# A change to a kernel

A Trainium2 kernel in Tile. Each change is traced through the code before it is run; then its result is given, and at the end why.

## The inputs

From the reference program:

~~~python
D_MODEL = 1024
BATCH = 1
SEQ = 256
DEPTH = 2
M_HEADS = 4
M_QK_DIM = 128
M_V_DIM = 256
M_QK_WIDTH = M_HEADS * M_QK_DIM
M_V_WIDTH = M_HEADS * M_V_DIM
M_CHUNK = 64
CONV_K = 4
A_Q_HEADS = 16
A_KV_HEADS = 4
A_HEAD_DIM = 64
A_GROUP = A_Q_HEADS // A_KV_HEADS
A_Q_WIDTH = A_Q_HEADS * A_HEAD_DIM
A_KV_WIDTH = A_KV_HEADS * A_HEAD_DIM
WINDOW = 128
N_BUCKETS = 32
MAX_DISTANCE = 128
D_FF = 4 * D_MODEL
EPS = 1e-6
IN_SIZES = (2 * M_QK_WIDTH, M_V_WIDTH, M_V_WIDTH, M_HEADS, M_HEADS,
            A_Q_WIDTH, A_KV_WIDTH, A_KV_WIDTH, D_MODEL, D_MODEL)
N_IN = sum(IN_SIZES)
DEPTH_2 = 1
HEAD_DIM = 64
N_HEADS_MOBA = 8
N_HEADS_SB = 8
W_MOBA = N_HEADS_MOBA * HEAD_DIM
W_SB = N_HEADS_SB * HEAD_DIM
MOBA_BLOCK = 256
MOBA_TOPK = 3
Q_CHUNK = 128
PEER_HEADS = 8
PEER_NKEYS = 128
PEER_N_EXPERTS = PEER_NKEYS * PEER_NKEYS
PEER_QDIM = 256
PEER_HALF = PEER_QDIM // 2
PEER_TOPK = 16
PEER_TOK_CHUNK = 128
RMS_EPS = 1e-6
IN_WIDTH = sum(IN_SPLITS)
_drawn_inputs = setup_inputs
def setup_inputs(seed=0):
    out = dict(first_inputs(seed))
    for name, value in second_inputs(seed + 1).items():
        if name != "x":
            out[name + "_2"] = value
    return out
def setup_inputs(seed=0):
    import zlib
    import numpy as np
    out = dict(_drawn_inputs(seed))
    spreads = {}
    factors = {'conv_b': 3.53,
     'b_igate': 64.0,
     'attn_sinks': 3.911,
     'norm1_g_2': 3.935,
     'norm2_g_2': 17.102,
     'final_norm_g_2': 27.971}
    for name, (base, spread) in spreads.items():
        noise = np.random.default_rng([zlib.crc32(name.encode()), seed]).standard_normal(out[name].shape)
        drawn = base * np.exp(spread * noise) if base else spread * noise
        out[name] = __import__('jax').numpy.asarray(drawn.astype(out[name].dtype))
    for name, factor in factors.items():
        out[name] = (out[name] * factor).astype(out[name].dtype)
    return out
~~~

## The kernel

This version passes the check below. Parts that the changes do not touch are left out, as marked.

~~~python
import math
from collections import deque
import numpy as np
import concourse.bass as bass
import concourse.tile as tile
from concourse import mybir
F32 = mybir.dt.float32
F32R = mybir.dt.float32r
F16 = mybir.dt.float16
U32 = mybir.dt.uint32
AF = mybir.ActivationFunctionType
OP = mybir.AluOpType
PSUM = bass.MemoryType.PSUM
D = 1024
T = 256
KT = 8
EPS = 1e-6
NEG = -1e30
BW = 15
PR = (1.25, 1.65, 1.6, 1.5)
PZ = 2
GI = 3
LOOK, LAG, HI, LO, RAW = 4, 1, 6, 5, 3
FIRST, PIECE = 4, 512
NC = 32
NS, NA, NX, NB = 52, 60, 84, 96
KB = 0.61
GS = 2.0 ** 15
PK_G = 0
PK_CW = 56
PK_CB = PK_CW + 64
PK_BG = PK_CB + 16
PK_SK = PK_BG + 4
PK_WG = PK_SK + 32
PK_N = PK_WG + 320
C_ID = 0
C_IO = 128
C_TRI = 256
C_CM = 384
C_ZM = 640
C_OH = 1024
C_ON = 1408
C_N = 1792
Q_HEADS = [(j, 4 + j) if j < 4 else (4 + j, 8 + j) for j in range(8)]
# ... lines 45 to 95 left out
def lay_out(inp):
# ... lines 97 to 101 left out
    def tk(w, j):
        k = w.shape[0] // 128
        n = 16 // k
        b = w[:, j * n * 128:(j + 1) * n * 128].reshape(k, 128, n, 128)
        return b.transpose(1, 2, 0, 3).reshape(128, 2048)
    def mk(w, c0, nc, k0):
        nk = 2048 // nc
        b = w[k0 * 128:(k0 + nk) * 128, c0:c0 + nc].reshape(nk, 128, nc)
        return b.transpose(1, 0, 2).reshape(128, 2048)
    order = plan()
    wst = np.empty((len(order), 128, 2048), np.float32)
    waq = [f["w_in"][l][:, offs["aq"] + aqcols] for l in range(2)]
    wba = [f["w_branch_a"][l][aqcols] for l in range(2)]
# ... lines 115 to 152 left out
    def colv(a):
        return a.reshape(-1, 128).T
# ... lines 155 to 202 left out
class Weights:
    def __init__(self, nc, pool, wst, order):
        self.nc, self.pool, self.wst, self.order = nc, pool, wst, order
        self.raw, self.his, self.halves = {}, {}, {}
        self.loaded = self.split = self.done = self.used = 0
    def load(self):
        if self.loaded < len(self.order):
            t = self.pool.tile([128, 2048], F32, name="raw", tag="raw", bufs=RAW)
            n = 1024 if self.loaded < FIRST else 2048
            for o in range(0, 2048, n):
                self.nc.sync.dma_start(t[:, o:o + n], self.wst[self.loaded][:, o:o + n])
            self.raw[self.loaded] = t
            self.loaded += 1
    def load_first(self, between):
        t = self.pool.tile([128, 2048], F32, name="raw", tag="raw", bufs=RAW)
        self.nc.sync.dma_start(t[:, :1024], self.wst[0][:, :1024])
        between()
        self.nc.sync.dma_start(t[:, 1024:], self.wst[0][:, 1024:])
        self.raw[0] = t
        self.loaded = 1
    def pieces(self, i):
        n = 1024 if i >= FIRST else PIECE
        return [slice(j, j + n) for j in range(0, 1024, n)]
    def first(self):
        p, h = divmod(self.split, 2)
        while self.loaded <= p:
            self.load()
        hi = self.pool.tile([128, 1024], F32R, name="whi", tag="whi", bufs=HI)
        for s in self.pieces(self.split):
            self.nc.scalar.copy(hi[:, s], self.raw[p][:, h * 1024:(h + 1) * 1024][:, s])
        self.his[self.split] = hi
        self.split += 1
    def second(self):
        p, h = divmod(self.done, 2)
        hi = self.his.pop(self.done)
        lo = self.pool.tile([128, 1024], F32R, name="wlo", tag="wlo", bufs=LO)
        for s in self.pieces(self.done):
            self.nc.vector.tensor_sub(lo[:, s], self.raw[p][:, h * 1024:(h + 1) * 1024][:, s], hi[:, s].bitcast(F32))
        self.halves[self.done] = (hi, lo)
        self.done += 1
        if h == 1:
            del self.raw[p]
            self.load()
    def pump(self, upto):
        n = 2 * len(self.order)
        while self.split < min(upto, n) or self.done < min(upto - LAG, n):
            if self.split < min(upto, n) and self.split <= self.done + LAG:
                self.first()
            else:
                self.second()
    def get(self, nm):
        assert self.order[self.used // 2][0] == nm, (self.order[self.used // 2], nm)
        self.pump(self.used + 1 + LOOK)
        r = self.halves.pop(self.used)
        self.used += 1
        return r
    def get_all(self, nm, n):
        self.pump(self.used + 2 + LOOK)
        r = [self.halves.pop(self.used + i) for i in range(n)]
        self.used += n
        assert self.order[(self.used - 1) // 2][0] == nm
        return r
def body(tc, wst, xt, pk_d, cst_d, alibi_d, mg_d, fg_d, sk_d, rb_d, out):
    nc = tc.nc
    with tc.tile_pool(name="main", bufs=1) as sp, tc.tile_pool(name="wk", bufs=1) as wk, \
            tc.tile_pool(name="ws", bufs=1) as wp, tc.tile_pool(name="ps", bufs=1, space=PSUM) as ps, \
            tc.tile_pool(name="dr", bufs=1, space=bass.MemoryType.DRAM) as dr, tc.manual_schedule():
        pools = {}
        def slot(tag, dt=F32, n=2048):
            return pools["at"].tile([128, n], dt, name=tag, tag=tag)
        ws = Weights(nc, wp, wst, plan())
        mm, act, dve = nc.tensor.matmul, nc.scalar.activation, nc.vector
        def bank(tag, n):
            return ps.tile([128, 512], F32, name=tag, tag=tag, bufs=n)
        def mmb():
            return bank("mm", 3)
        def acb():
            return bank("ac", 4)
        def sdb():
            return bank("sd", 1)
        def v3(t, a, b, off=0):
            return t[:, off:off + a * b].rearrange("p (a b) -> p a b", a=a)
        def cat(o, n):
            return pools["cst"][:, o - 256:o - 256 + n]
        def r8(tag):
            return v3(slot(tag, F32R), 8, T)
        XR = sp.tile([128, NB - NX, T], F32, name="X")
        X = XR[:, :8]
        nc.scalar.preload_act_table_set("exp_and_others")
        ws.load_first(lambda: [nc.sync.dma_start(X[:, 2 * j:2 * j + 2], v3(xt, 2, T, off=512 * j)) for j in range(4)])
        pk = wk.tile([128, PK_N], F32, name="pk")
        nc.scalar.dma_start(pk[:, :PK_CW], pk_d[:, :PK_CW])
        cst = wk.tile([128, 256], F32, name="cst")
# ... lines 296 to 301 left out
        ones = wk.tile([128, 256], F32, name="ones")
# ... lines 303 to 306 left out
        mhalf = wk.tile([128, 2], F32, name="mhalf")
        dve.memset(mhalf, -0.5)
        lanes = [deque(), deque(), deque()]
        clock = [0, 0.0, 1.0, 0.0, 1.0]
        pending = []
        def advance(lane):
            while lane:
                try:
                    next(lane[0])
                    return
                except StopIteration:
                    lane.popleft()
        def tick():
            clock[1] += clock[2]
            while clock[1] >= 1:
                clock[1] -= 1
                clock[0] ^= 1
                advance(lanes[clock[0]])
            clock[3] += clock[4]
            while clock[3] >= 1:
                clock[3] -= 1
                advance(lanes[2])
        def weave(gens, budget):
            gens, left = deque(gens), budget
            while gens:
                g = gens.popleft()
                try:
                    left -= next(g)
                except StopIteration:
                    continue
                gens.append(g)
                if left <= 0:
                    left += budget
                    yield
        def table_act(t, func):
            act(t, t, func)
            clock[1] -= PZ
        def idle(n):
            for _ in range(n):
                yield
        def start(gens, rate):
            clock[2] = rate
            for i, g in enumerate(gens):
                lanes[i % 2].append(g)
            return gens
        def finish(gens):
            while any(g.gi_frame is not None for g in gens):
                for lane in lanes:
                    advance(lane)
        def drain(which=(0, 1, 2)):
            while any(lanes[i] for i in which):
                for i in which:
                    advance(lanes[i])
        def flush(n=99):
            while pending and n:
                pending.pop(0)()
                n -= 1
        def three(out_ap, hi, lo, ah, al, first, last):
            mm(out_ap, hi, ah, start=first, stop=False, skip_group_check=True)
            mm(out_ap, hi, al, start=False, stop=False, skip_group_check=True)
            mm(out_ap, lo, ah, start=False, stop=last, skip_group_check=True)
        def prod_t(nm, act_parts, done, n, nk=KT, outer=(), k2=False, mid=None, keep=False, more=False):
            if k2:
                ah, al = [{k: t[:, k // 2, k % 2] for k in range(nk)} for t in act_parts]
            else:
                ah, al = [{k: t[:, k] for k in range(nk)} for t in act_parts]
            def step(p, b, w, k, o):
                s = slice(o * 128, o * 128 + 128)
                three(p[:, b * T:b * T + T], w[0][:, s], w[1][:, s], ah[k], al[k], k == 0 and b == 0, k == nk - 1)
            def first(k):
                if k % 2:
                    flush(1)
            for j in range(n):
                p = acb() if (mid or more) and j > 1 - more else mmb()
                if nk == KT and j in outer:
                    w = ws.get_all(nm, 2)
                    for k in range(nk):
                        for b in range(2):
                            step(p, b, w[b], k, k)
                        first(k)
                        if k % 2 and k < 7:
                            tick()
                elif nk == KT:
                    for b in range(2):
                        w = ws.get(nm)
                        for k in range(nk):
                            step(p, b, w, k, k)
                            first(k)
                            if k == 3 or (k == 7 and b == 0):
                                tick()
                else:
                    w = ws.get(nm)
                    for b in range(2):
                        for k in range(nk):
                            step(p, b, w, k, b * nk + k)
                            first(k)
                        if b == 0:
                            tick()
                if j == 0 and mid:
                    nop = [lambda: None]
                    pending.extend(nop * mid[2] + [mid[0]] + nop * mid[3] + [mid[1]])
                pending.append(lambda j=j, p=p: done(j, p))
                tick()
            if not keep:
                flush()
        def prod_m(nm, act_parts, done, n, nc_):
            ah, al = act_parts
            kh = 1024 // nc_
            for j in range(n):
                p = [mmb(), mmb()]
                for h in range(KT // kh):
                    hi, lo = ws.get(nm)
                    for t in range(2):
                        o = p[t][:, :nc_]
                        for kk in range(kh):
                            k = h * kh + kk
                            s = slice(kk * nc_, (kk + 1) * nc_)
                            a, b = ah[:, k, t * 128:t * 128 + 128], al[:, k, t * 128:t * 128 + 128]
                            mm(o, a, hi[:, s], start=k == 0, stop=False)
                            mm(o, a, lo[:, s], start=False, stop=False)
                            mm(o, b, hi[:, s], start=False, stop=k == KT - 1)
                        if h == 0 and t == 0:
                            flush()
                        if h < KT // kh - 1 or t == 0:
                            tick()
                pending.append(lambda j=j, p=p: done(j, p))
                tick()
            flush()
        def parts(hi, lo, src):
            nc.scalar.copy(hi, src)
            dve.tensor_sub(lo, src, hi.bitcast(F32))
        def b2(t):
            return t[:, None, :].to_broadcast([128, 2, T])
        H = [sp.tile([128, 8, T], F32R, name=n) for n in ("Hh", "Hl")]
        acc = XR[:, 8:10].rearrange("p a b -> p (a b)")
        Rb, Rb8 = XR[:, 10], XR[:, 11]
        rt = wk.tile([128, 2], F32, name="rt")
        gff = wk.tile([128, 8], F32, name="gff")
        def exp_ln():
            nc.scalar.preload_act_table_set("natural_log_exp_and_others")
        def gain(i):
            return pk[:, PK_G + 8 * i:PK_G + 8 * i + 8]
        def sum_sq(a, g=None):
            sq = None
            for j in range(4):
                new = wk.tile([128, 512], F32, name="sq", bufs=2) if j else a
                if g is None:
                    act(v3(new, 2, T), X[:, 2 * j:2 * j + 2], AF.Square)
                else:
# ... lines 456 to 465 left out
        def norm_pair(j, g):
            for k in (2 * j, 2 * j + 1):
                act(H[0][:, k], X[:, k], AF.Identity, scale=g[:, k:k + 1])
            for k in (2 * j, 2 * j + 1):
                dve.scalar_tensor_tensor(H[1][:, k], X[:, k], g[:, k:k + 1], H[0][:, k].bitcast(F32),
                                         op0=OP.mult, op1=OP.subtract)
        sums = []
        def norm_sums(*later, now=True, ahead=LOOK):
            if ahead is not None:
                ws.pump(ws.used + 2 + ahead)
            later = list(later)
            if now:
                for _ in sum_sq(acc):
                    pass
            else:
                later[:0] = [(acc, None)]
            sums[:] = [sum_sq(a, g) for a, g in later]
            lanes[2].extend(sums)
        def token_sums(*accs):
            p = sdb()
            for i, a in enumerate(accs):
                for t in range(2):
                    mm(p[:, 2 * i + t:2 * i + t + 1], a[:, t * 128:t * 128 + 128], ones[:, :1], start=True, stop=True,
                       skip_group_check=True)
            return p
        def over_tokens(p, o, r):
            for t in range(2):
                mm(p[:, o + t * 128:o + t * 128 + 128], r[:, t:t + 1].to_broadcast([128, 128]), ident, start=True,
                   stop=True, skip_group_check=True)
        def rsqrt(a):
            nc.gpsimd.tensor_tensor(a, a, mhalf[:, :a.shape[1]], op=OP.pow)
        def rsqrt_mean(out, sums, n=D):
            dve.tensor_scalar(out, sums, 1.0 / n, EPS, op0=OP.mult, op1=OP.add)
            rsqrt(out)
        def mean_a():
            finish(sums)
            rsqrt_mean(rt, token_sums(acc)[:, :2])
        def mean_b():
            p = sdb()
            over_tokens(p, 0, rt)
            dve.tensor_copy(Rb, p[:, :T])
            act(Rb8, p[:, :T], AF.Copy, scale=0.125)
        mean_r = (mean_a, mean_b, 6, 3)
        mean_0 = (mean_a, mean_b, 9, 4)
        def mean_r2(acc2):
            r1 = wk.tile([128, 4], F32, name="r1")
            def a():
                finish(sums)
                p = token_sums(acc, acc2)
                rsqrt_mean(r1[:, :2], p[:, :2])
                dve.tensor_tensor(rt, p[:, 2:4], r1[:, :2], op=OP.mult)
                dve.tensor_tensor(rt, rt, r1[:, :2], op=OP.mult)
                rsqrt_mean(rt, rt)
                dve.tensor_mul(rt, rt, r1[:, :2])
            def b():
# ... lines 521 to 525 left out
                r1b = pools["at"].tile([128, T], F32, name="r1b", tag="junk")
                dve.tensor_copy(r1b, p[:, T:])
                def rest():
                    for k in range(KT):
                        dve.scalar_tensor_tensor(X[:, k], X[:, k], gain(6)[:, k:k + 1], r1b, op0=OP.mult, op1=OP.mult)
                        if k % 2:
                            yield
                lanes[2].append(rest())
            return a, b, 11, 5
        BT = []
        def bias_load():
            BT.extend(v3(slot(f"BT{i}"), 8, T) for i in range(2))
            rb = wk.tile([32, 16], F32, name="rb")
            nc.sync.dma_start(rb, rb_d)
            oh, row = [pools["at"].tile([128, 768], F32, name="oh", tag="L", bufs=2) for _ in range(2)]
            nc.sync.dma_start(oh, cst_d[:, C_OH:])
            return rb, oh, row[:16, :384]
        def bias_table(rb, oh, row):
# ... lines 544 to 548 left out
            d = dr.tile([16, n, 384], F32, name="toep")
            nc.gpsimd.dma_start(d, row[:, None, :].to_broadcast([16, n, 384]))
            for i in range(2):
                for a in range(0, 128, n):
                    src = bass.AP(tensor=d.tensor, offset=d.offset + 8 * i * n * 384 + 127 - a,
                                  ap=[[383, n], [n * 384, 8], [1, 256]])
                    nc.gpsimd.dma_start(BT[i][a:a + n], src)
            yield
        OW = ((0, 128), (128, 256))
        def scores(j, Q, K, kblk, stick):
            p = [acb(), acb()]
            rows = [slice(64 * e, 64 * e + 64) for e in range(2)]
            if stick:
                for e, r in enumerate(rows):
                    mm(p[e][:, :T], K[r, kblk, :128], Q[r, j], start=True, stop=True)
                for e, r in enumerate(rows):
                    mm(p[e][:, T:384], K[r, kblk, 128:], Q[r, j, 128:], start=True, stop=True, skip_group_check=True)
            else:
                for e, r in enumerate(rows):
                    mm(p[e][:, :128], Q[r, j, :128], K[r, kblk, :128], start=True, stop=True)
                for e, r in enumerate(rows):
                    mm(p[e][:, 128:384], Q[r, j, 128:], K[r, kblk], start=True, stop=True, skip_group_check=True)
            return p
        def values(j, P, V, vcol, Y):
            p = acb()
            rows = [slice(64 * e, 64 * e + 64) for e in range(2)]
            cols = [slice(vcol + 64 * e, vcol + 64 * e + 64) for e in range(2)]
            for e in range(2):
                mm(p[rows[e], :T], V[:, 0, cols[e]], P[:, e, :T], start=True, stop=False, skip_group_check=True)
            for e in range(2):
                mm(p[rows[e], 128:T], V[:, 1, cols[e]], P[:, e, T:], start=False, stop=True, skip_group_check=True)
            yield
            nc.scalar.copy(Y[0][:, j], p[:, :T])
            yield
            dve.tensor_sub(Y[1][:, j], p[:, :T], Y[0][:, j].bitcast(F32))
            yield
        def soft_pair(j, Q, K, V, kblk, bias, sink, Y):
            at = pools["at"]
            sm = at.tile([128, 5, 2, 2], F32, name="sm", bufs=2)
            p = scores(j, Q, K, kblk, False)
            yield
            L = at.tile([128, 2, 384], F32, name="L", bufs=2)
            for e in range(2):
                for b, (o, w) in enumerate(OW):
                    dve.tensor_tensor_reduce(L[:, e, o:o + w], p[e][:, o:o + w], bias(e)[:, 256 - w:], 1.0,
                                             NEG if sink is None else sink[:, e:e + 1], op0=OP.add, op1=OP.max,
                                             accum_out=sm[:, 0, e, b:b + 1])
            dve.tensor_scalar_mul(sm[:, 1], sm[:, 0], -1.0)
            yield
            for e in range(2):
                for b, (o, w) in enumerate(OW):
                    act(L[:, e, o:o + w], L[:, e, o:o + w], AF.Exp, bias=sm[:, 1, e, b:b + 1],
                        accum_out=sm[:, 2, e, b:b + 1])
                if sink is not None:
                    act(sm[:, 3, e], sm[:, 1, e], AF.Exp, bias=sink[:, e:e + 1])
                yield
            if sink is not None:
                dve.tensor_add(sm[:, 2], sm[:, 2], sm[:, 3])
            dve.reciprocal(sm[:, 4], sm[:, 2])
            for b, (o, w) in enumerate(OW):
                l = L[:, :, o:o + w]
                dve.tensor_tensor(l, l, sm[:, 4, :, b:b + 1].to_broadcast([128, 2, w]), op=OP.mult)
            yield
            p = [acb(), acb()]
            for e in range(2):
                for i in range(3):
                    nc.tensor.transpose(p[e][:, i * 128:i * 128 + 128], L[:, e, i * 128:i * 128 + 128], ident)
            yield
            for e in range(2):
                nc.scalar.copy(L[:, e], p[e][:, :384])
            yield
            yield from values(j, L, V, 128 * kblk, Y)
        def stick_pair(j, Q, K, V, s, sums, Y):
            p = scores(j, Q, K, j, True)
            yield
            z = pools["at"].tile([128, 2, 384], F32, name="L", bufs=2)
            for e in range(2):
                dve.tensor_tensor(z[:, e], p[e][:, :384], cat(C_ZM, 384), op=OP.add)
            dve.scalar_tensor_tensor(s, z, -1.0, z, op0=OP.mult, op1=OP.min)
            yield
            act(s, s, AF.Exp)
            act(s, s, AF.Ln, bias=1.0)
            yield
            dve.scalar_tensor_tensor(s, z, 0.0, s, op0=OP.max, op1=OP.add)
            yield
            tri, one, hl = sums
            nc.scalar.copy(hl[:, 0], s)
            yield
            dve.tensor_sub(hl[:, 1], s, hl[:, 0].bitcast(F32))
            yield
            pa, pb = [acb()[:, :2 * n].rearrange("p (e t) -> p e t", e=2) for n in (T, 128)]
            for i in range(2):
                mm(pa, tri, hl[:, i, :, :T], start=i == 0, stop=False, skip_group_check=True)
            for i in range(2):
                mm(pa[:, :, 128:], one, hl[:, i, :, T:], start=False, stop=i == 1, skip_group_check=True)
            for i in range(2):
                mm(pb, tri, hl[:, i, :, T:], start=i == 0, stop=i == 1, skip_group_check=True)
            yield
            dve.tensor_tensor(z[:, :, :T], z[:, :, :T], pa, op=OP.subtract)
            dve.tensor_tensor(z[:, :, T:], z[:, :, T:], pb, op=OP.subtract)
            yield
            act(z, z, AF.Exp)
            yield
            yield from values(j, z, V, 128 * j, Y)
        def mixer(l):
            CV, MQt, MV, MOt = slot("CV", n=8 * 259), slot("MQ"), slot("MV", n=8 * 257), slot("MO")
            MQ, MO = v3(MQt, 8, T), v3(MOt, 2, 1024)
            AQ, KV = v3(slot("AQ"), 8, T), slot("KV")
            GBt = slot("GB")
            GB = v3(GBt, 8, T)
            HA = (r8("HA"), r8("HB"))
            AK, AV = v3(KV, 2, T), v3(KV, 2, 256, off=512)
            MV4 = MV[:, :2 * 4 * 257].rearrange("p (t h c) -> p t h c", t=2, h=4)
            CVx = CV[:, :8 * 259].rearrange("p (a b) -> p a b", a=8)
            mgb = KV[:, 1024:2048]
            (nc.gpsimd if l else nc.sync).dma_start(mgb, bass.AP(tensor=mg_d.tensor, offset=mg_d.offset + l * D,
                                             ap=[[0, 128], [1, D]]))
            wg = [pools["at"].tile([128, 160], F32R, name=n, tag="hm", bufs=2) for n in ("wgh", "wgl")]
            def ev_scaled(dst, r):
                def f(j, p):
                    dve.tensor_tensor(dst[:, 2 * j:2 * j + 2], v3(p, 2, T), b2(r), op=OP.mult)
                return f
            if l == 0:
                lanes[2].append(bias_table(*bias))
            prod_t("aq", H, ev_scaled(AQ, Rb8), 4, outer=(0,) if l else (), mid=mean_r if l else mean_0)
            parts(wg[0], wg[1], pk[:, PK_WG + 160 * l:PK_WG + 160 * l + 160])
            prod_t("ak", H, ev_scaled(AK, Rb), 1)
            def ev_av(j, p):
                for t in range(2):
                    act(AV[:, t], p[t][:, :256], AF.Copy, scale=rt[:, t:t + 1])
            prod_m("av", H, ev_av, 1, 256)
            G = acc[:4].rearrange("p (a b) -> p a b", a=2)
# ... lines 681 to 689 left out
            acol = wk.tile([128, 2, 4], F32, name="acol")
            expm = wk.tile([128, 2, 4], F32, name="expm")
            nM = pools["at"].tile([4, T], F32, name="nM")
            nMd = dr.tile([4, T], F32, name="nMd", bufs=2)
            def gates():
                ig, F = G[:, 0], G[:, 1]
                ww = pools["at"].tile([128, 2, T], F32, name="ww", tag="hm", bufs=2)
# ... lines 697 to 714 left out
                yield
                p = sdb()
                for t in range(2):
                    s = slice(t * 128, t * 128 + 128)
                    nc.tensor.transpose(p[:, 4 * t:4 * t + 4], ig[:, s], ident[:4, :4])
                    nc.tensor.transpose(p[:, 8 + 4 * t:12 + 4 * t], w2[:, s], ident[:4, :4])
                dve.tensor_copy(acol, v3(p, 2, 4))
                act(expm, v3(p, 2, 4, off=8), AF.Exp)
                dve.scalar_tensor_tensor(expm, expm, EPS, expm, op0=OP.mult, op1=OP.mult)
                yield
            c = PK_SK + 16 * l
            exp_ln()
            swa = start([soft_pair(j, AQ, AK, AV, j // 4, lambda e, j=j: BT[j // 4][:, 2 * (j % 4) + e],
                                   pk[:, c + 2 * j:c + 2 * j + 2], HA) for j in range(8)], PR[0])
            dve.memset(CVx[:, :, :3], 0.0)
            def ev_mqk(j, p):
                dve.tensor_tensor(CVx[:, 2 * j:2 * j + 2, 3:], v3(p, 2, T), b2(Rb), op=OP.mult)
            def conv():
                for c in range(8):
                    w = pk[:, PK_CW + 32 * l + 4 * c:PK_CW + 32 * l + 4 * c + 4]
                    bcol = pk[:, PK_CB + 8 * l + c:PK_CB + 8 * l + c + 1]
                    act(MQ[:, c], CVx[:, c, 0:T], AF.Identity, scale=w[:, 0:1], bias=bcol)
                    for i in range(1, 4):
                        dve.scalar_tensor_tensor(MQ[:, c], CVx[:, c, i:i + T], w[:, i:i + 1], MQ[:, c],
                                                 op0=OP.mult, op1=OP.add)
# ... lines 740 to 744 left out
                yield
            lanes[2].append(gates())
            prod_t("mqk", H, ev_mqk, 4)
            lanes[2].append(conv())
            dve.memset(MV4[:, :, :, 256:257], 1.0)
            def ev_mv(j, p):
                for t in range(2):
                    act(MV4[:, t, 2 * j:2 * j + 2, :256], v3(p[t], 2, 256), AF.Copy, scale=rt[:, t:t + 1])
            prod_m("mv", H, ev_mv, 2, 512)
            def ev_mo(j, p):
                for t in range(2):
                    act(MO[:, t, 512 * j:512 * j + 512], p[t], AF.Copy, scale=rt[:, t:t + 1])
            prod_m("mo", H, ev_mo, 2, 512)
            table_act(MOt, AF.Sigmoid)
            exp_ln()
            HM = []
            def gated():
                for t in range(2):
                    dve.tensor_mul(MO[:, t], MO[:, t], mgb)
                    yield
                nc.gpsimd.dma_start(mgb, bass.AP(tensor=nMd.tensor, offset=nMd.offset, ap=[[0, 128], [1, 4 * T]]))
                yield from idle(GI)
                HM.extend(slot(tag, F32R).rearrange("p (h e t) -> p h e t", h=4, e=2) for tag in ("CV", "AQ"))
                start([mlstm(h) for h in range(4)], PR[3])
                yield
            def mlstm(h):
                kq, nm = acb(), mgb[:, h * T:h * T + T]
                q, k = MQ[:, h], MQ[:, 4 + h]
                mm(kq[:, :T], k[:, :128], q, start=True, stop=True)
                mm(kq[:, T:384], k[:, 128:], q[:, 128:], start=True, stop=True, skip_group_check=True)
                yield
                W = pools["at"].tile([128, 2, 384], F32, name="L", bufs=2)[:, 0]
                cm = cat(C_CM, T)
                dve.scalar_tensor_tensor(W[:, :T], nm, acol[:, 0, h:h + 1], cm, op0=OP.add, op1=OP.add)
                dve.scalar_tensor_tensor(W[:, T:384], nm[:, 128:T], acol[:, 1, h:h + 1], cm[:, :128],
                                         op0=OP.add, op1=OP.add)
                yield
                act(W, W, AF.Exp)
                yield
                dve.scalar_tensor_tensor(W, kq[:, :384], 128 ** -0.5, W, op0=OP.mult, op1=OP.mult)
                yield
                N = [acb(), acb()]
                mm(N[0][:, :257], W[:, :128], MV4[:, 0, h], start=True, stop=True)
                mm(N[1][:, :257], W[:, 128:T], MV4[:, 0, h], start=True, stop=False)
                mm(N[1][:, :257], W[:, T:384], MV4[:, 1, h], start=False, stop=True)
                yield
                sm = wk.tile([128, 3, 2], F32, name="sm", bufs=3)
                junk = pools["at"].tile([128, 256], F32, name="junk")
                for t in range(2):
                    act(junk, N[t][:, :256], AF.Square, accum_out=sm[:, 0, t:t + 1])
                    act(sm[:, 1, t:t + 1], N[t][:, 256:257], AF.Square, scale=EPS ** 0.5)
                yield
                dve.tensor_tensor(sm[:, 1], sm[:, 1], expm[:, :, h], op=OP.max)
                dve.scalar_tensor_tensor(sm[:, 2], sm[:, 0], 1.0 / 256, sm[:, 1], op0=OP.mult, op1=OP.add)
                rsqrt(sm[:, 2])
                yield
                hm = pools["at"].tile([128, 2, 256], F32, name="hm", bufs=2)
                for t in range(2):
                    dve.scalar_tensor_tensor(hm[:, t], N[t][:, :256], sm[:, 2, t:t + 1],
                                             MO[:, t, 256 * h:256 * h + 256], op0=OP.mult, op1=OP.mult)
                yield
                p = acb()
                for c in range(2):
                    for t in range(2):
                        nc.tensor.transpose(p[:, c * T + t * 128:c * T + t * 128 + 128],
                                            hm[:, t, c * 128:c * 128 + 128], ident)
                yield
                nc.scalar.copy(HM[0][:, h], v3(p, 2, T))
                yield
                dve.tensor_sub(HM[1][:, h], v3(p, 2, T), HM[0][:, h].bitcast(F32))
                yield
            lanes[2].append(gated())
            prod_t("gb", H, ev_scaled(GB, Rb), 4)
            table_act(GBt, AF.Sigmoid)
            def ev_ba(j, p):
                s = slice(2 * j, 2 * j + 2)
                dve.tensor_tensor(GB[:, s], v3(p, 2, T), GB[:, s], op=OP.mult)
            finish(swa)
            prod_t("ba", HA, ev_ba, 4)
            GAt = slot("HA")
            GA = v3(GAt, 8, T)
# ... lines 826 to 828 left out
            Y = (r8("HB"), r8("KV"))
            prod_t("bm", HM, merge(GA, GB, Y), 4, k2=True)
            residual("wo", Y, gain(2 * l + 1))
        def merge(GA, GB, Y):
            def f(j, p):
                s = slice(2 * j, 2 * j + 2)
                dve.tensor_tensor(GA[:, s], v3(p, 2, T), GA[:, s], op=OP.mult)
                dve.tensor_add(GA[:, s], GA[:, s], GB[:, s])
                parts(Y[0][:, s], Y[1][:, s], GA[:, s])
            return f
        def residual(nm, Y, g):
            def ev(j, p):
                dve.tensor_add(X[:, 2 * j:2 * j + 2], v3(p, 2, T), X[:, 2 * j:2 * j + 2])
                norm_pair(j, g)
            prod_t(nm, Y, ev, 4, outer=(0,))
            norm_sums()
        def mlp(g, g2=None, acc2=None):
            U = (v3(slot("CV", F32R), 4, 512), v3(slot("MQ", F32R), 4, 512))
            RL = slot("MV")
            banks = [acb() for _ in range(4)]
            def ev_up(j, p):
                rl = RL[:, 512 * (j % 4):512 * (j % 4) + 512]
                sq = wk.tile([128, 512], F32, name="sq", bufs=2)
                dve.scalar_tensor_tensor(v3(rl, 2, T), v3(p, 2, T), 0.0, b2(Rb), op0=OP.max, op1=OP.mult)
                act(sq, rl, AF.Square)
                parts(U[0][:, j % 4], U[1][:, j % 4], sq)
            def down(kt, w, bs):
                hi, lo = w
                i, o = (kt // 2) % 4, (kt % 2) * T
                for b in bs:
                    if b == 1:
                        flush()
                    for c in (2 * b, 2 * b + 1):
                        s = slice(c * 128, c * 128 + 128)
                        three(banks[b][:, (c % 2) * T:(c % 2) * T + T], hi[:, s], lo[:, s],
                              U[0][:, i, o:o + T], U[1][:, i, o:o + T], kt == 0 and c % 2 == 0, kt == 31)
            for j in range(16):
                prod_t("up", H, lambda _, p, j=j: ev_up(j, p), 1, outer=() if j else (0,), mid=None if j else mean_r,
                       keep=True)
                if j > 1:
# ... lines 869 to 873 left out
            for b in range(4):
# ... lines 875 to 877 left out
                norm_pair(b, g)
            norm_sums(*([(acc2, g2)] if acc2 is not None else []))
        def mixer2(acc2):
            ALI = v3(slot("BT0"), 8, T)
            nc.gpsimd.dma_start(ALI, alibi_d.rearrange("p (a b) -> p a b", a=8))
            qk = [slot("MV"), slot("MO")]
            QA, KA, QB, KB = [v3(qk[i // 2], 4, T, off=1024 * (i % 2)) for i in range(4)]
            vv = slot("KV")
            VA, VB = v3(vv, 2, 512), v3(vv, 2, 512, off=1024)
            GAt, GBt = slot("HA"), slot("GB")
            GA, GB = v3(GAt, 8, T), v3(GBt, 8, T)
            ya, yb = slot("AQ", F32R), slot("HB", F32R)
            YA = (v3(ya, 4, T), v3(ya, 4, T, off=1024))
            YB = (v3(yb, 4, T), v3(yb, 4, T, off=1024))
            def ev(dst, r):
                def f(j, p):
                    dve.tensor_tensor(dst[:, 2 * j:2 * j + 2], v3(p, 2, T), b2(r), op=OP.mult)
                return f
            def ev_v(dst):
                def f(j, p):
                    for t in range(2):
                        act(dst[:, t], p[t], AF.Copy, scale=rt[:, t:t + 1])
                return f
            prod_t("qa", H, ev(QA, Rb8), 2, outer=(0,), mid=mean_r2(acc2), keep=True)
            prod_t("ka", H, ev(KA, Rb), 2, more=True)
            prod_m("va", H, ev_v(VA), 1, 512)
            exp_ln()
            moba = start([soft_pair(j, QA, KA, VA, j, lambda e, j=j: ALI[:, 2 * j + e], None, YA)
                          for j in range(4)], PR[1])
            prod_t("qb", H, ev(QB, Rb8), 2)
            prod_t("kb", H, ev(KB, Rb), 2)
            prod_m("vb", H, ev_v(VB), 1, 512)
            SS = slot("BT1")
            sr = [slot(n, F32R) for n in ("CV", "MQ")]
            tri, one = sr[0][:, :128], sr[1][:, :128]
            nc.scalar.copy(tri, cat(C_TRI, 128))
            nc.scalar.copy(one, ones[:, :128])
            hl = [t[:, 128:1664].rearrange("p (i e t) -> p i e t", i=2, e=2) for t in sr]
            stick = start([stick_pair(j, QB, KB, VB, v3(SS, 2, 384, off=1024 * (j % 2)), (tri, one, hl[j % 2]), YB)
                           for j in range(4)], PR[2])
            prod_t("g2a", H, ev(GA, Rb), 4)
            prod_t("g2b", H, ev(GB, Rb), 4)
            table_act(GAt, AF.Sigmoid)
            table_act(GBt, AF.Sigmoid)
            def ev_om(j, p):
                s = slice(2 * j, 2 * j + 2)
                dve.tensor_tensor(GA[:, s], v3(p, 2, T), GA[:, s], op=OP.mult)
            finish(moba)
            prod_t("om", YA, ev_om, 4, nk=4)
            finish(stick)
            Y = (r8("CV"), r8("MQ"))
            prod_t("os", YB, merge(GB, GA, Y), 4, nk=4)
            residual("mix", Y, gain(5))
        def peer():
            Af = pools["pr"].tile([128, NX * T], F32, name="A")
            A = v3(Af, NX, T)
            H2 = H
            def part(col, n):
                return Af[:, col:col + n]
            def blocks(i, n):
                i %= NB
                return A[:, i:i + n] if i < NX else XR[:, i - NX:i - NX + n]
            o = NS * T
            SK = v3(part(o, 2048), 16, 128)
# ... lines 942 to 949 left out
            SC = v3(part(o - 4096, 4096), 32, 128)
            i1T, i2T = [pools["pr"].tile([128, T], F16, name=n) for n in ("i1T", "i2T")]
            gT = pools["pr"].tile([128, T], F32, name="gT")
            gp = pools["pr"].tile([128, 2, T], F16, name="gp")
            io8 = pools["pr"].tile([128, 128, 8], F16, name="io8")
            dve.tensor_copy(io8, iota[:, :, None].to_broadcast([128, 128, 8]))
            def normed():
                for k in range(KT):
                    dve.scalar_tensor_tensor(A[:, k], X[:, k], gain(5)[:, k:k + 1], Rb, op0=OP.mult, op1=OP.mult)
                    if k % 2:
                        yield
            def top16(vals, idx, src):
                dve.max(out=vals[:, :8], in_=src)
                yield 0.2
                dve.max_index(out=idx[:, :8], in_max=vals[:, :8], in_values=src)
                yield 0.2
                dve.match_replace(out=src, in_to_replace=vals[:, :8], in_values=src, imm_value=-3e38)
                yield 0.2
                dve.max(out=vals[:, 8:], in_=src)
                yield 0.2
                dve.max_index(out=idx[:, 8:], in_max=vals[:, 8:], in_values=src)
                yield 0.2
            def ev_q(j, p):
                nc.scalar.copy(qs[j % 3], p)
                pending[:0] = [lambda: None, lambda: score(j)]
            def score(j):
                q = qs[j % 3]
# ... lines 977 to 983 left out
                if j == 3:
                    lanes[0].append(normed())
                lanes[2].append(weave([top16(st[:, t, 2 * j + b], it[:, t, 2 * j + b], SC[:, 4 * j + 2 * b + t])
                                       for b in range(2) for t in range(2)], KB))
                if j == 7:
                    lanes[2].append(weave([route(t) for t in range(2)], KB))
                    lanes[2].append(gate_parts())
            def route(t):
                r = NS * T + 3072 + 2432 * t
                CAND = v3(part(r, 8 * 136), 8, 136)
# ... lines 994 to 1028 left out
                mx = wk.tile([128, 8], F32, name="mx", bufs=2)
# ... lines 1030 to 1034 left out
                for q in range(2):
# ... lines 1036 to 1048 left out
                    if q == 0:
# ... lines 1050 to 1054 left out
                        yield 0.2
                yield KB
                p = acb()
                nc.tensor.transpose(p[:, :128], ef[:, t, 0], ident)
# ... lines 1059 to 1063 left out
            def gate_parts():
                dve.tensor_scalar_mul(gT, gT, GS)
                dve.tensor_copy(gp[:, 0], gT)
                dve.tensor_sub(gp[:, 1], gT, gp[:, 0])
                yield
            def gate_blocks(i0, n, psum):
# ... lines 1070 to 1072 left out
                own = max(0, min(n, NX - i0 % NB))
                tiles = [(0, own)] if own == n else [(0, own), (own, n)]
                def one_hot(out, src, c0, c, t0, m):
                    dve.tensor_tensor(out, io8[:, c0:c0 + c, :m], src[:, None, t0:t0 + m].to_broadcast([128, c, m]),
                                      op=OP.is_equal)
                def scale(t0, m, p):
                    g = p[:, :m * w].rearrange("p (t i) -> p i t", t=m)
                    if both:
                        gs = pools["pr"].tile([128, 36, 8], F32, name="gs")[:, :n, :m]
                        nc.scalar.copy(gs, g[:, :n])
                        yield
                        dve.tensor_add(gs, gs, g[:, n:])
                        g = gs
                    for a, b in tiles:
                        d = blocks(i0 + a, b - a)[:, :, t0:t0 + m]
                        dve.tensor_tensor(d, d, g[:, a:b], op=OP.mult)
                def mms(t0, m, o2, o1):
                    p = psum()
                    for i in range(m):
                        for q in range(1 if both else 2):
                            mm(p[:, i * w:i * w + w], o2[:, :, i], o1[:, :, :n, i] if both else o1[:, q, :n, i],
                               start=i == 0 and q == 0, stop=both or q == 1, skip_group_check=True)
                    return t0, m, p
                last = None
                for t0 in range(0, T, step):
                    m = min(step, T - t0)
                    o2 = pools["pr"].tile([128, 128, 8], F16, name="o2", bufs=2)
                    e1 = pools["pr"].tile([128, NA, 8], F16, name="e1")[:, :n, :m]
                    o1 = pools["pr"].tile([128, 2, NA, 8], F16, name="o1", bufs=2)
# ... lines 1102 to 1116 left out
            xs = dr.tile([128, 8 * T], F32, name="xs")
# ... lines 1118 to 1121 left out
            def ev_u(i):
                def f(_, p):
                    act(blocks(i, 2), v3(p, 2, T), AF.Gelu)
                return f
            def us(a, b):
                for i in range(a, b, 2):
                    prod_t("u", H2, ev_u(i), 1, outer=() if i else (0,), keep=True)
# ... lines 1129 to 1135 left out
            def split_w(j):
                w = (wk.tile([128, 2, T], F32R, name="wvh", tag="sq", bufs=2),
                     pools["pr"].tile([128, 2, T], F32R, name="wvl", bufs=2))
                parts(w[0], w[1], blocks(2 * j, 2))
                return w
            def v_step(i, b, w, hl, first, last):
                t, n = divmod(i, 2)
                a, c = w[0][:, b, t * 128:t * 128 + 128], w[1][:, b, t * 128:t * 128 + 128]
                hi, lo = [x[:, 512 * n:512 * n + 512] for x in hl]
                mm(banks[i], a, hi, start=first, stop=False)
                mm(banks[i], a, lo, start=False, stop=False)
                mm(banks[i], c, hi, start=False, stop=last)
# ... lines 1148 to 1172 left out
            XT = v3(part(12288, 2048), 2, D)
            XG = v3(part(14336, 2048), 2, D)
            gtb = part(16384, D)
            junk = part(17408, 512)
            fs = wk.tile([128, 2, 4], F32, name="fs")
            def finish_prep():
                x = v3(part(8192, 2048), 8, T)
                nc.gpsimd.dma_start(x, v3(xs, 8, T))
                nc.gpsimd.dma_start(gtb, bass.AP(tensor=fg_d.tensor, offset=fg_d.offset, ap=[[0, 128], [1, D]]))
                for t in range(2):
                    for n in range(2):
                        p = mmb()
                        for c in range(4):
                            nc.tensor.transpose(p[:, c * 128:c * 128 + 128], x[:, 4 * n + c, t * 128:t * 128 + 128], ident)
                        yield
                        nc.scalar.copy(XT[:, t, 512 * n:512 * n + 512], p)
                        yield
            def finish_half(i):
                t, n = divmod(i, 2)
                s = slice(512 * n, 512 * n + 512)
                xs, xg = XT[:, t, s], XG[:, t, s]
                dve.scalar_tensor_tensor(xs, banks[i], 1.0 / GS, xs, op0=OP.mult, op1=OP.add)
                act(junk, xs, AF.Square, accum_out=fs[:, t, n:n + 1])
                dve.tensor_mul(xg, xs, gtb[:, s])
                if n:
                    dve.tensor_add(fs[:, t, 2:3], fs[:, t, :1], fs[:, t, 1:2])
                    rsqrt_mean(fs[:, t, 3:], fs[:, t, 2:3])
            def finish_tile(t, queue):
                a, b = XG[:, t, :512], XG[:, t, 512:]
                o = out[0, t * 128:t * 128 + 128]
                act(a, a, AF.Copy, scale=fs[:, t, 3:])
                queue.dma_start(o[:, :512], a)
                dve.tensor_scalar(b, b, fs[:, t, 3:], None, op0=OP.mult)
                nc.sync.dma_start(o[:, 512:], b)
# ... lines 1207 to 1223 left out
        with tc.tile_pool(name="at", bufs=1) as pools["at"]:
# ... lines 1225 to 1235 left out
            pools["cst"] = pools["at"].tile([128, C_OH - 256], F32, name="catt")
# ... lines 1237 to 1243 left out
        with tc.tile_pool(name="pr", bufs=1) as pools["pr"]:
            peer()
_OUTS = [((1, T, D), "float32")]
def kernel(**inputs):
# ... lines 1248 to 1251 left out
    for name, a in lay_out(inputs).items():
        arrays[f"in_{name}_dram"] = a
        args.append(nc.dram_tensor(f"in_{name}_dram", a.shape, mybir.dt.from_np(a.dtype), kind="ExternalInput").ap())
    for i, (shape, dtype) in enumerate(_OUTS):
        dt = mybir.dt.from_np(np.dtype(dtype))
        args.append(nc.dram_tensor(f"out_{i}_dram", shape, dt, kind="ExternalOutput").ap())
# ... lines 1258 to 1262 left out
~~~

## The check

Each version is built for the chip and then run in the instruction-level simulator with its race detector on. The run must end, and the outputs must be finite and agree with the reference within bounds. A version can fail by a data race, a semaphore race, a deadlock, NaN or inf, wrong values, a read of memory that it has not written, or a refusal by the build. The simulator fills memory that was never written with NaN and refuses most reads of bytes that still belong to an earlier tile. Tile gives a tile its slot at its first write; tiles of one tag take their slots in the order in which the code first writes them, while other ready work may be reordered; a deadlock over slots is found when the kernel is built.

## Change 1, to the kernel above

~~~diff
--- before.py
+++ after.py
@@ -24,6 +24,7 @@
 FIRST, PIECE = 4, 512
 NC = 32
 NS, NA, NX, NB = 52, 60, 84, 96
+TILES = "tiles"
 KB = 0.61
 GS = 2.0 ** 15
 PK_G = 0
@@ -321,7 +322,7 @@
             while clock[1] >= 1:
                 clock[1] -= 1
                 clock[0] ^= 1
-                advance(lanes[clock[0]])
+                advance(lanes[clock[0]] or lanes[1 - clock[0]])
             clock[3] += clock[4]
             while clock[3] >= 1:
                 clock[3] -= 1
@@ -349,6 +350,20 @@
             for i, g in enumerate(gens):
                 lanes[i % 2].append(g)
             return gens
+        def together(a, b):
+            left, tiled = [a, b], True
+            while left:
+                for g in list(left):
+                    try:
+                        r = next(g)
+                    except StopIteration:
+                        left.remove(g)
+                        continue
+                    if not tiled or g is left[-1]:
+                        yield
+                tiled = bool(left) and r is TILES
+        def start_pairs(gens, rate):
+            return start([together(gens[i], gens[i + 1]) for i in range(0, len(gens), 2)], rate)
         def finish(gens):
             while any(g.gi_frame is not None for g in gens):
                 for lane in lanes:
@@ -616,7 +631,7 @@
             yield
             for e in range(2):
                 nc.scalar.copy(L[:, e], p[e][:, :384])
-            yield
+            yield TILES
             yield from values(j, L, V, 128 * kblk, Y)
         def stick_pair(j, Q, K, V, s, sums, Y):
             p = scores(j, Q, K, j, True)
@@ -648,7 +663,7 @@
             dve.tensor_tensor(z[:, :, T:], z[:, :, T:], pb, op=OP.subtract)
             yield
             act(z, z, AF.Exp)
-            yield
+            yield TILES
             yield from values(j, z, V, 128 * j, Y)
         def mixer(l):
             CV, MQt, MV, MOt = slot("CV", n=8 * 259), slot("MQ"), slot("MV", n=8 * 257), slot("MO")
@@ -724,7 +739,7 @@
                 yield
             c = PK_SK + 16 * l
             exp_ln()
-            swa = start([soft_pair(j, AQ, AK, AV, j // 4, lambda e, j=j: BT[j // 4][:, 2 * (j % 4) + e],
+            swa = start_pairs([soft_pair(j, AQ, AK, AV, j // 4, lambda e, j=j: BT[j // 4][:, 2 * (j % 4) + e],
                                    pk[:, c + 2 * j:c + 2 * j + 2], HA) for j in range(8)], PR[0])
             dve.memset(CVx[:, :, :3], 0.0)
             def ev_mqk(j, p):
@@ -902,7 +917,7 @@
             prod_t("ka", H, ev(KA, Rb), 2, more=True)
             prod_m("va", H, ev_v(VA), 1, 512)
             exp_ln()
-            moba = start([soft_pair(j, QA, KA, VA, j, lambda e, j=j: ALI[:, 2 * j + e], None, YA)
+            moba = start_pairs([soft_pair(j, QA, KA, VA, j, lambda e, j=j: ALI[:, 2 * j + e], None, YA)
                           for j in range(4)], PR[1])
             prod_t("qb", H, ev(QB, Rb8), 2)
             prod_t("kb", H, ev(KB, Rb), 2)
@@ -913,7 +928,7 @@
             nc.scalar.copy(tri, cat(C_TRI, 128))
             nc.scalar.copy(one, ones[:, :128])
             hl = [t[:, 128:1664].rearrange("p (i e t) -> p i e t", i=2, e=2) for t in sr]
-            stick = start([stick_pair(j, QB, KB, VB, v3(SS, 2, 384, off=1024 * (j % 2)), (tri, one, hl[j % 2]), YB)
+            stick = start_pairs([stick_pair(j, QB, KB, VB, v3(SS, 2, 384, off=1024 * (j % 2)), (tri, one, hl[j % 2]), YB)
                            for j in range(4)], PR[2])
             prod_t("g2a", H, ev(GA, Rb), 4)
             prod_t("g2b", H, ev(GB, Rb), 4)
~~~

### Trace

1. The diff, hunk by hunk.
- `TILES = "tiles"`: a Python marker, with no buffer.
- `tick`: `advance(lanes[clock[0]] or lanes[1 - clock[0]])` falls back to the other lane when the chosen one is empty.
- `together`, `start_pairs`: two generators become one lane entry. No tile is made here, but the order in which the tiles of tags `ac`, `L`, `sm` are first written changes.
- `soft_pair` and `stick_pair`: the last `yield` before `values` becomes `yield TILES`.
- `swa`: 8 generators become 4 entries. `moba`: 4 become 2. `stick`: 4 become 2. swa and moba use `L` (bufs=2), `ac` (4 banks) and `sm` (bufs=2 in `at`); stick uses `L` and `ac`, and also `SS` and `hl`.

2. The marker and other consumers. Lane 0/1 values are discarded by `advance` (`next(lane[0])`). `weave` does arithmetic on yielded values (`left -= next(g)`), but it is given `top16` and `route`, never a `soft_pair`. `together` itself yields None. No type error arises.

3. The fallback in `tick`. If both lanes are empty, the expression gives an empty deque and `advance` does nothing. If one is empty, the other moves on every count. While both are filled, `clock[0] ^= 1` still makes them alternate strictly.

4. `together(a, b)` by hand. It starts with `tiled = True`. First visit: `next(a)`, no yield because `a` is not `left[-1]`; `next(b)`, then yield. Both scores are issued in one visit. `r` is None, so `tiled` becomes False. Visit 2 runs `a`'s second step, visit 3 `b`'s second step, and so on. At the end of the loop `r` belongs to `b`; both have the same number of steps, so both reach TILES in one round. The next round then runs both first steps of `values` in one visit. When `a` ends it is removed from `left` while the loop runs over a copy, which is safe; with `b` alone `left[-1]` is `b`. The generator ends properly, so `finish` would end.

5. How many heads are open at once? `start` holds `lanes[i % 2].append(g)`. For swa the entries are (0,1), (2,3), (4,5), (6,7), so one lane holds (0,1),(4,5) and the other (2,3),(6,7). Both lanes are advanced alternately. Before the change two heads were in flight; now four are. Call the lane visited first A with heads A1, A2, and the other B with B1, B2. `start` sets `clock[2]` to 1.25, and the ticks of `prod_t("mqk", ...)` drive the visits.

6. Order of first writes, by visits:
- A visit 1: `p = scores(...)` with `p = [acb(), acb()]` for A1 and A2: `ac` tiles #0 to #3.
- B visit 1: scores of B1 and B2: `ac` #4 to #7.
- A visit 2: A1 writes `L` #0. B visit 2: B1 writes `L` #1.
- A visit 3: A2 writes `L` #2. B visit 3: B2 writes `L` #3.
- Later visits: exponentials for e=0 and e=1, the normalisation, then the transposes, where A1 takes `ac` #8 and #9.
The printed `mqk` product uses `mmb()`, since `mid` is None and `more` is False, so it adds no `ac` tile. Part of `gates` is left out; its printed bank is `sdb()`. Extra `ac` tiles there would not free any.

7. Can four scores pass through four banks? #4 and #5 need two banks freed. A1's `tensor_tensor_reduce` into `L` #0 is the last read of #0 and #1. `L` has two slots, so this runs, after the earlier `oh` and `row` tiles of that tag are done with. B1's scores then land, B1 writes `L` #1, and its two banks become free for #6 and #7, the scores of B2. So this crowding alone does not stop anything if ready work can be reordered.

8. Can A2 now leave its banks? Its first use of them writes `L` #2, with `L = at.tile([128, 2, 384], F32, name="L", bufs=2)`. Both slots are held by A1 and B1. A1's `L` is read until `mm(... P[:, e, T:] ...)` in `values`, and before that by `nc.tensor.transpose(p[e]..., L[:, e, ...], ident)`. Those transposes need `ac` #8 and #9. At that point A2 holds #2 and #3 and B2 holds #6 and #7: all four banks. Each is held until its owner writes an `L` tile.

9. The cycle is therefore: `L` #2 waits for the release of A1's or B1's `L`; A1's release waits for its transposes in `ac` #8; that waits for a bank of A2 or B2; A2's waits for `L` #2. B1 fares the same, since its transpose banks come after #9 in the tag order, and B2's `L` #3 comes after `L` #2. Is there a way out by reordering ready work? Tiles of a tag are first written in code order, so #8 cannot overtake #6 and #7, nor `L` #3 overtake #2. No order frees a bank.

10. If order is instead strict on each engine, as `tc.manual_schedule()` suggests, the jam is shorter: A2's `L` write stands on VectorE before A1's `dve.tensor_tensor(l, l, sm[:, 4, ...])`, yet waits for A1's `L` to be released, which includes that later instruction. In that order the later instruction cannot pass. The result is the same.

11. The remaining places, briefly. moba has entries (0,1) and (2,3), again one per lane, with the same `L` and `ac` counts: the same cycle. In stick the two `z` tiles per lane also share tag `L` with bufs=2, and `SS` and `hl[j % 2]` are shared by heads 0 and 2, now interleaved in time. Head 2's write of `s` can fall between head 0's write and its last read, which would make values wrong, since tracked ordering keeps the program order and not the meaning. That comes later than swa. PE operands and partitions in `values` are untouched, so no legality question arises, and no space is added.

12. Weighing. The slot cycle in swa of layer 0 is met first and holds under both readings of the schedule, and slot cycles are found at the build. The overwritten `SS`/`hl` in stick would be wrong values but is never reached. The forecast is a deadlock over the slots of `L` and `ac`.

Verdict before the run: it deadlocks (chance of passing: 4 in 100).

### Result

The version deadlocked.

~~~text
DeadlockException: Deadlock detected!
Tile raw_720 (needed by I-721, InstDMACopy from kernel.py::214) is waiting for a slot of tag 'raw' (without tag= or offset=, a tile's tag is its name) of pool 'ws' (bufs=3); all of that tag's slots are held by raw_452, raw_513, raw_609.
Tile L_708 (needed by I-709, InstCustomDveAnt from kernel.py::608) is waiting for a slot of tag 'L' (without tag= or offset=, a tile's tag is its name) of pool 'at' (bufs=2); all of that tag's slots are held by L_683, L_702.
Tile sm_630 (needed by I-709, InstCustomDveAnt from kernel.py::608) is waiting for a slot of tag 'sm' (without tag= or offset=, a tile's tag is its name) of pool 'at' (bufs=2); all of that tag's slots are held by sm_623, sm_651.
If the tiles on a line above must be live at the same time, raise bufs= for their tag or give some of them another tag.
  line 1273, in kernel: with tile.TileContext(nc) as tc:
~~~

## Trying a fix

Steps 8 and 9 found it: L_708 is the third `L` tile, refused while L_683 and L_702 hold both slots; sm_630 and raw_720 wait alongside. `start_pairs` must keep one pair open, in stick too, with the mlstm heads still behind swa in both lanes.

~~~diff
--- before.py
+++ after.py
@@ -364,5 +364,9 @@
                 tiled = bool(left) and r is TILES
         def start_pairs(gens, rate):
-            return start([together(gens[i], gens[i + 1]) for i in range(0, len(gens), 2)], rate)
+            pairs = [together(gens[i], gens[i + 1]) for i in range(0, len(gens), 2)]
+            clock[2] = rate
+            for lane in lanes[:2]:
+                lane.extend(pairs)
+            return pairs
         def finish(gens):
             while any(g.gi_frame is not None for g in gens):
~~~

Both lanes hold the same pair generators, so every visit advances one pair and the next starts only after it ends. Two heads need at most two `L`, two `sm` and four `ac` tiles, and `SS` and `hl` are never shared by open heads. An exhausted generator is popped by the other lane. The mlstm heads now start in near lockstep, each with at most two banks. Left-out drains are the remaining risk, a small one. Chance of passing: 90 in 100.

The patched version passed the check.

The patched version passes, not run on a chip. It cures the fault: one pair is open at a time. It gives up overlap between pairs and beside a pair's end. "Steps 8 and 9 found it" is too wide: their `ac` cycle is not in the message, and step 10 gives the `L` wait without it. The `stick` and `moba` hunks were not tested alone, nor was the need to keep `mlstm` behind swa.

## Why change 1 failed

The rule comes from the message and the code: where each engine keeps its order, a first write that waits for a slot holds back all that stands behind it on its engine, and the build deadlocks if every release that could give the slot needs something held back in this way. Here the third `L` waits on VectorE ahead of the `dve.tensor_tensor(l, l, ...)` that both open `L` tiles still need. More tiles asked for than slots is not enough alone: by step 6 the code asks for eight `ac` tiles before the first are read, and the message names none of them. Before the change each of the two lanes ran its heads one after another, so two heads were open and the two slots of `L` and of `sm` sufficed.

On a chip. The build stops while the instructions are being ordered, so no program exists and nothing reaches a chip.

The trace in hindsight. The forecast was right. Steps 5, 6 and 10 decided it: four heads open, the third `L` asked for by the second head of the first pair, and its VectorE write ahead of the reads that would free a slot.

Step 12 says "over the slots of `L` and `ac`"; the message names `L`, `sm` and `raw`, and no `ac` tile. The `sm` tag, 2 slots for 4 heads, was listed in step 1 and then dropped.

The bank cycle in steps 8 and 9 is not in the message; the result neither shows nor refutes it.

The second fault in step 11, heads 0 and 2 sharing `SS` and `hl` while interleaved, is sound from the code but not run. The patched version lacks it, since pair (2,3) starts after pair (0,1) ends.

To carry over. When a change pairs generators that already alternate over lanes, count the tiles that the generators open at once ask for and compare that with `bufs` of every tag they first write, here `L`, `sm` and `ac`. Where the count is larger, ask whether the release that is needed stands behind the waiting write, or needs something that does. Check also other generators, such as `mlstm`, that share such a tag and may run in the other lane.
